# A change to a kernel

A Trainium2 kernel in raw Bass. Each change is traced through the code before it is run; then its result is given, and at the end why.

## The inputs

From the reference program:

~~~python
D_MODEL = 1024
BATCH = 1
SEQ = 256
DEPTH = 2
N_MIXERS = 2
N_LAYERS_A = (DEPTH + 1) // 2
N_LAYERS_B = DEPTH // 2
A_HEADS = 4
A_QK_DIM = D_MODEL // (2 * A_HEADS)
A_V_DIM = D_MODEL // A_HEADS
A_CHUNK = 128
A_HQ = A_HEADS * A_QK_DIM
A_HV = A_HEADS * A_V_DIM
A_IN_COLS = 2 * A_HQ + 2 * A_HV + 2 * A_HEADS
B_HEADS = 8
B_HEAD_DIM = D_MODEL // (2 * B_HEADS)
B_V_DIM = 2 * B_HEAD_DIM
B_ROT_DIM = B_HEAD_DIM // 4
ROPE_THETA = 500000.0
Q_BLOCK = 128
B_IN_COLS = 3 * D_MODEL
N_EXPERTS = 16
N_GROUPS = 4
EXPERTS_PER_GROUP = N_EXPERTS // N_GROUPS
TOP_K = 2
D_EXPERT = 512
MOE_BLOCK = 128
EPS = 1e-6
RW_HEADS = 8
RW_HEAD = 64
RW_DIM = RW_HEADS * RW_HEAD
RW_LORA_W = 64
RW_LORA_A = 64
RW_LORA_G = 128
RW_SPLITS = [RW_DIM, 2 * RW_DIM, 3 * RW_DIM, 3 * RW_DIM + RW_LORA_W,
             3 * RW_DIM + RW_LORA_W + RW_LORA_A]
SG_GROUPS = 4
SG_CHUNK = 128
SG_GROUP_DIM = 128
SG_DIM = SG_GROUPS * SG_GROUP_DIM
AB_IN_DIM = AB_SHIFT_DIM + 2 * SG_DIM
MLA_HEADS = 16
def setup_inputs(seed=0):
    out = dict(first_inputs(seed))
    for name, value in second_inputs(seed + 1).items():
        if name != "x":
            out[name + "_2"] = value
    return out
def setup_inputs(seed=0):
    import zlib
    import numpy as np
    out = dict(_drawn_inputs(seed))
    spreads = {}
    factors = {'a_h_norm': 3.146,
     'b_q_norm': 5.425,
     'b_k_norm': 7.773,
     'b_lam_k1': 2.699,
     'b_lam_k2': 3.351,
     'b_o_norm': 3.678,
     'rw_w2_2': 8.0,
     'rw_a0_2': 2.877,
     'rw_k_k_2': 8.0,
     'rw_k_a_2': 4.887,
     'rw_gn_g_2': 8.0,
     'rw_gn_b_2': 7.707,
     'sg_ln_g_2': 8.0,
     'sg_ln_b_2': 8.0,
     'sg_b_2': 2.749,
     'mla_q_norm_2': 8.0,
     'mla_kv_norm_2': 8.0,
     'moe_b_group_2': 8.0,
     'moe_b_expert_2': 8.0}
    for name, (base, spread) in spreads.items():
        noise = np.random.default_rng([zlib.crc32(name.encode()), seed]).standard_normal(out[name].shape)
        drawn = base * np.exp(spread * noise) if base else spread * noise
        out[name] = jnp.asarray(drawn.astype(out[name].dtype))
    for name, factor in factors.items():
        out[name] = (out[name] * factor).astype(out[name].dtype)
    return out
~~~

## The kernel

This version passes the check below. Parts that the changes do not touch are left out, as marked.

~~~python
from contextlib import ExitStack, contextmanager
import math
import numpy as np
import concourse.bass as bass
from concourse import mybir
F32 = mybir.dt.float32
I32 = mybir.dt.int32
ALU = mybir.AluOpType
ACT = mybir.ActivationFunctionType
AX_X = mybir.AxisListType.X
P = 128
D = 1024
KT = D // P
S = 256
TT = S // P
RING = 6
# ... lines 17 to 26 left out
NEG = -1e30
RC = 32
# ... lines 29 to 35 stand in the diff
    c = {}
    c["ident"] = np.eye(P)
# ... lines 38 to 42 left out
    c["iota"] = np.broadcast_to(np.arange(S)[None, :], (P, S))
# ... lines 44 to 78 left out
    names, at, parts = {}, 0, []
# ... lines 80 to 117 left out
def linker(eng, sem):
    count = [0]
    def link(ins):
        count[0] += 1
        ins.then_inc(sem, 1)
        eng.wait_ge(sem, count[0])
    return link
def marker(eng, sem):
# ... lines 126 to 130 left out
    def need(mark_no):
        eng.wait_ge(sem, mark_no)
# ... lines 133 to 135 left out
class Chip:
    def __init__(self, nc, t, ctx, cnames):
# ... lines 138 to 145 left out
        self.PS = ctx.enter_context(nc.psum_tensor("PS", [P, 8, BANK], F32))
# ... lines 147 to 161 left out
        self.slot_loaded = [ctx.enter_context(nc.semaphore(f"slot_loaded{i}")) for i in range(RING)]
        self.slot_free = [ctx.enter_context(nc.semaphore(f"slot_free{i}")) for i in range(RING)]
        self.plan = []
# ... lines 165 to 170 stand in the diff
        return self.vec[:, at + j:at + j + w]
    def const(self, name):
        at, w = self.cnames[name]
        return self.consts[:, at:at + w]
    def row(self, name, j=0, w=None):
        at, ww = RCOL[name]
        w = ww if w is None else w
        return self.t["rows"][0:1, at + j:at + j + w].to_broadcast([P, w])
    def unit(self, u):
        _, a, b = self.plan[u].shape
        return self.ring[:, u % RING, 0:a * b].rearrange("p (a b) -> p a b", b=b)
    def loaded(self, eng, u):
        eng.wait_ge(self.slot_loaded[u % RING], 16 * (u // RING + 1))
# ... lines 184 to 190 stand in the diff
        sp.dma_start(self.unit(v), self.plan[v]).then_inc(self.slot_loaded[v % RING], 16)
    def spare(self, i):
        x, at = self.spare_plan[self.spare_used][i]
        _, a, b = x.shape
        return self.big[:, 2 * BUF * at:2 * BUF * at + a * b].rearrange("p (a b) -> p a b", b=b)
    def load_spare(self, sp, i):
# ... lines 197 to 202 stand in the diff
def w_units(w, widths=None):
    k, n = w.shape
    v = w.rearrange("(k p) n -> p k n", p=P)
    out, at = [], 0
# ... lines 207 to 212 left out
def project(C, tag, tiles, units, evict, on="act", nb=4, loads=(), late={}, late_evict=None,
            vector=None, vector_end=None, scalar_at={}, tensor_at={}, tensor_end=None, vector_at={}):
    nc = C.nc
    u0 = C.used
    last_of = {}
    for i, (u, _, _, _) in enumerate(tiles):
        if u is not None:
            last_of[u] = i
    with stage(nc, tag, "chain summed evicted late_evicted aside reply landed") as (
            block, chain, summed, evicted, late_evicted, aside, reply, landed):
        @block.sync
# ... lines 224 to 229 stand in the diff
        def gone(eng, i):
            if i in late:
                eng.wait_ge(late_evicted, sum(j in late for j in range(i + 1)))
            else:
                eng.wait_ge(evicted, sum(j not in late for j in range(i + 1)))
# ... lines 235 to 253 left out
        def evictions(eng):
            link = linker(eng, chain)
            for i, (u, _, M, N) in enumerate(tiles):
# ... lines 257 to 262 left out
                eng.wait_ge(summed, i + 1)
                if u is not None and last_of[u] == i:
                    eng.sem_inc(C.freed(u0 + u), 1)
                evict(eng, i, C.PS[0:M, i % nb, 0:N]).then_inc(evicted, 1)
# ... lines 267 to 276 left out
        if late or vector:
            @block.vector
            def _(dve):
# ... lines 280 to 282 left out
                for i in sorted(late):
                    dve.wait_ge(summed, i + 1)
                    late_evict(link, i, C.PS[0:tiles[i][2], i % nb, 0:tiles[i][3]]).then_inc(late_evicted, 1)
# ... lines 286 to 288 left out
def cm_tiles(C, u, x, cols=None, m=P, kt=KT, at=0):
# ... lines 290 to 293 left out
def tm_tiles(C, u, x, kt=KT, cols=slice(None)):
# ... lines 295 to 297 left out
def norm(C, tag, src, groups, per, mat, n, eps, sq, out, post=None, affine=None, center=None, floor=None,
# ... lines 299 to 301 left out
    src, sq = v(src), v(sq)
    x = src if center is None else v(center)
    gb = min(2, groups)
    banks = groups // gb
    by_root = floor is not None
    step = 2
    steps = per * gb // step
    with stage(nc, tag, "chain made mean_sum centered squared square_sum logged root scaled landed") as (
# ... lines 310 to 320 stand in the diff
                    sp.wait_ge(landed, 16 * len(loads))
        @block.vector
        def _(dve):
            link = linker(dve, chain)
            if before is not None:
# ... lines 326 to 354 left out
        def _(act):
            for b in range(banks):
                for i in range(steps):
# ... lines 358 to 362 left out
                    nc.scalar.activation(sq[:, j:j + step, :], x[:, j:j + step, :], ACT.Square).then_inc(squared, 1)
# ... lines 364 to 400 left out
def modulated_norm(C, tag, gain, shift, scale, loads=(), before=None, ahead=()):
# ... lines 402 to 409 left out
def layer_norm(C, tag, src, g, b, loads=(), before=None, ahead=()):
    norm(C, tag, src, 1, KT, C.ones[:, :], D, LN_EPS_COL, C.B[1], C.B[3][:, 0:S].unsqueeze(1),
         affine=(C.X[:, :, :], g, b), center=C.B[2], loads=loads, before=before, ahead=ahead)
ADA_BANK = 7
def ada_unit(C, pe, at, u, last_u=23):
# ... lines 415 to 426 left out
        last = C.nc.vector.tensor_scalar(acc, w[:, k, :], c, None, ALU.mult) if k == 0 else \
# ... lines 428 to 433 left out
        last = C.nc.tensor.matmul(C.PS[:, bank, at + j:at + j + 1], fold[:, j * P:(j + 1) * P], C.ones[:, 0:1],
                                  start=True, stop=True)
# ... lines 436 to 440 left out
def begin(C):
# ... lines 442 to 448 left out
    with stage(nc, "begin", names) as (block, chain, small_in, x_in, cleared, silu, windowed, squared, square_sum, logged,
# ... lines 450 to 466 left out
        def _(act):
# ... lines 468 to 478 left out
            nc.scalar.copy(rows, C.PS[:, ADA_BANK, :]).then_inc(taken, 1)
# ... lines 480 to 483 left out
        def _(pe):
# ... lines 485 to 494 left out
            pe.wait_ge(taken, 1)
# ... lines 496 to 499 left out
        def _(dve):
# ... lines 501 to 520 left out
            dve.sem_inc(modulated, 1)
# ... lines 522 to 524 left out
def add_residual(C, gate):
    def evict(dve, i, ps):
        return C.nc.vector.scalar_tensor_tensor(C.X[:, i, :], ps, gate[:, i:i + 1], C.X[:, i, :], ALU.mult, ALU.add)
    return evict
def add_alpha(C, dst):
    def evict(dve, i, ps):
        return C.nc.vector.scalar_tensor_tensor(dst[:, i, :], C.X[:, i, :], ALPHA, ps, ALU.mult, ALU.add)
    return evict
def attention(C, tag, items, scale, causal, maps, scores, values, combine, buf, mask):
# ... lines 534 to 537 left out
    E = [buf[:, i * W:(i + 1) * W].rearrange("p (m k) -> p m k", m=maps) for i in range(4)]
    at = 4 * W
# ... lines 540 to 545 left out
    ahead = len(first)
    bank = lambda i, w0, w1: C.PS[:, first[i % ahead]:first[i % ahead] + maps, w0:w1]
    with stage(nc, tag, "chain scored limit expd probs transposed probs_T pv_done out") as (
            block, chain, scored, limit, expd, probs, transposed, probs_T, pv_done, out):
        @block.tensor
        def _(pe):
            for i in range(n + 4):
                if i < n:
                    h, qb = items[i]
                    if i >= ahead:
                        pe.wait_ge(expd, i - ahead + 1)
                    for m in range(maps):
                        pairs = scores(h, m, qb, nks[i])
# ... lines 559 to 658 left out
def mlstm(C):
# ... lines 660 to 663 left out
    NUM = tiles3(C.B[3])
# ... lines 665 to 672 left out
    at = [i for i, x in enumerate(ML_UNITS) if x == "w"]
    tiles = cm_tiles(C, at[0], C.H) + cm_tiles(C, at[1], C.H) + tm_tiles(C, at[2], C.H) + tm_tiles(C, at[3], C.H) \
        + cm_tiles(C, at[4], C.H) + cm_tiles(C, at[5], C.H) \
        + [(None, [(wg[:, k, 4 * g:4 * g + 4], C.H[:, k, :]) for k in range(KT)], 4, S) for g in range(2)]
    def evict(act, i, ps):
# ... lines 678 to 689 left out
    def fold(dve, link, evicted, aside, reply, landed):
        for n, at in enumerate(fold_at):
            link(ada_fold(C, dve, link, at, FOLD[n]))
            dve.sem_inc(C.freed(at), 1)
            dve.sem_inc(aside, 1)
# ... lines 695 to 704 left out
    with stage(nc, "ml_gate", "chain abs_z log1p u_ready u_T rows_taken rows_T") as (
            block, chain, abs_z, log1p, u_ready, u_T, rows_taken, rows_T):
        @block.vector
        def _(dve):
# ... lines 709 to 711 left out
            dve.sem_inc(abs_z, 1)
# ... lines 713 to 716 left out
            dve.sem_inc(u_ready, 1)
# ... lines 718 to 720 left out
            dve.sem_inc(u_ready, 1)
# ... lines 722 to 752 left out
    with stage(nc, "ml_mix", "chain bcast clamped expd scored weighted summed taken") as (
            block, chain, bcast, clamped, expd, scored, weighted, summed, taken):
        @block.tensor
        def _(pe):
# ... lines 757 to 762 left out
            def sums(h):
                pe.wait_ge(weighted, h + 1)
                if h:
                    pe.wait_ge(taken, h)
# ... lines 767 to 781 left out
        def _(dve):
# ... lines 783 to 798 left out
            def divide(h):
# ... lines 800 to 806 left out
                dve.sem_inc(taken, 1)
# ... lines 808 to 832 left out
    tiles = cm_tiles(C, 0, NUM) + cm_tiles(C, 1, NUM)
# ... lines 834 to 838 left out
def diff_attention(C):
# ... lines 840 to 849 left out
    at = [i for i, x in enumerate(DA_UNITS) if x == "w"]
    tiles = sum([cm_tiles(C, u, C.H) for u in at[0:4]], []) + tm_tiles(C, at[4], C.H) + tm_tiles(C, at[5], C.H)
    fold_at = [C.used + i for i, x in enumerate(DA_UNITS) if x == "a"]
    HELD = [C.B[8][:, i * 512:(i + 1) * 512] for i in range(4)]
    def evict(act, i, ps):
# ... lines 855 to 864 left out
    def tables(dve, link, aside):
# ... lines 866 to 878 left out
        dve.sem_inc(aside, 1)
# ... lines 880 to 894 left out
    with ExitStack() as held:
# ... lines 896 to 898 left out
        def square(c):
# ... lines 900 to 939 left out
        def vector_part(dve, link, evicted, aside, reply, landed):
            dve.wait_ge(landed, 16 * len(diff_attention_loads(C)))
            tables(dve, link, aside)
            for n in range(4):
                link(ada_fold(C, dve, link, fold_at[n], HELD[n]))
                dve.sem_inc(C.freed(fold_at[n]), 1)
                dve.sem_inc(folded, 1)
# ... lines 947 to 972 left out
    at = [i for i, x in enumerate(DA_OUT_UNITS) if x == "w"]
    fold_out = [C.used + i for i, x in enumerate(DA_OUT_UNITS) if x == "a"]
    LAST = [C.B[0][:, i * 512:(i + 1) * 512] for i in range(4)]
    def fold_one(n):
        def f(dve, link, aside, reply):
            link(ada_fold(C, dve, link, fold_out[n], LAST[n]))
            dve.sem_inc(C.freed(fold_out[n]), 1)
            dve.sem_inc(aside, 1)
# ... lines 981 to 992 left out
def mla_loads(C):
    m = C.B[9]
    return [(m[:, 0:P], C.const("rot_m")), (m[:, P:2 * P], C.const("causal_add")), (m[:, 256:512], C.const("cos_m")),
            (m[:, 512:768], C.const("sin_m"))]
def mla(C):
# ... lines 998 to 1001 left out
    CQ, CKV = tiles3(C.B[5], 0, 2), tiles3(C.B[5], 2, 2)
# ... lines 1003 to 1008 left out
    tiles = cm_tiles(C, 0, C.X) + cm_tiles(C, 1, C.X, m=96)
    def evict(act, i, ps):
# ... lines 1011 to 1017 stand in the diff
            nc.vector.scalar_tensor_tensor(both[:, j, :], both[:, j, :], w, R[:, j // 2, :], ALU.mult, ALU.mult)
    both = tiles3(C.B[5], 0, 4)
# ... lines 1020 to 1023 left out
    tiles = cm_tiles(C, 0, CQ, m=96, kt=2)
# ... lines 1025 to 1039 left out
    def evict(act, i, ps):
# ... lines 1041 to 1048 left out
    T = tiles3(C.B[7])
    order = sorted(late)
# ... lines 1051 to 1071 left out
    T = tiles3(C.B[0])
    project(C, "mla_out", cm_tiles(C, 0, O) + cm_tiles(C, 1, O), 2, add_alpha(C, T), on="dve",
            loads=cross_attention_loads(C))
# ... lines 1075 to 1077 left out
def cross_attention(C, tag, src, gain, bias):
    nc = C.nc
    M = tiles3(C.B[5])
# ... lines 1081 to 1083 left out
    tiles = cm_tiles(C, 0, M) + cm_tiles(C, 1, M) + tm_tiles(C, 2, M) + tm_tiles(C, 3, M)
    first_q = len(tiles)
    tiles += cm_tiles(C, 4, C.X) + cm_tiles(C, 5, C.X)
    def evict(act, i, ps):
# ... lines 1088 to 1093 left out
    cen, sq, r = tiles3(C.B[6]), tiles3(C.B[7]), C.B[8][:, 0:S]
    means, squares = C.PS[:, 4, 0:S], C.PS[:, 5, 0:S]
    with ExitStack() as held:
# ... lines 1097 to 1119 left out
        def act_squares(act, aside, evicted):
            for j in range(0, KT, 2):
                act.wait_ge(centered, j // 2 + 1)
                nc.scalar.activation(sq[:, j:j + 2, :], cen[:, j:j + 2, :], ACT.Square).then_inc(squared, 1)
# ... lines 1124 to 1141 left out
    T = tiles3(C.B[0])
# ... lines 1143 to 1146 left out
        self.E, self.cap = E, CAP
# ... lines 1148 to 1152 left out
        self.yg = b[:, 1024:2048]
        self.gT = b[:, 2048:2048 + S]
# ... lines 1155 to 1162 left out
        self.rank = C.route[:, 0:2 * w].rearrange("p (t e) -> p t e", t=TT)
        self.gate = C.route[:, 2 * w:4 * w].rearrange("p (t e) -> p t e", t=TT)
        self.iota = C.route[:, 136:136 + S]
        self.left = C.left[0:1, 0:32]
        self.order = C.left[0:1, 32:32 + E - FIXED]
# ... lines 1168 to 1190 left out
def route(C, tag, M, X, hier, ahead):
    nc = C.nc
    E, G = M.E, 4
# ... lines 1194 to 1201 left out
        at = o[0]
# ... lines 1203 to 1206 left out
    pair = take(24)
# ... lines 1208 to 1212 left out
    with stage(nc, tag, "chain logits sig chosen ranks ex") as (block, chain, logits, sig, chosen, ranks, ex):
# ... lines 1214 to 1252 left out
        def _(dve):
# ... lines 1254 to 1284 left out
            if hier:
                link(nc.vector.tensor_reduce(s2, mk, AX_X, ALU.max))
                link(nc.vector.tensor_tensor(ghot_in[:, 8:10], s2, s1, ALU.subtract))
                dve.sem_inc(ex, 1)
            pick_first(nc, link, mk, iota1, h2, tmp, mx, sh)
            link(nc.vector.tensor_tensor(sel, h1, h2, ALU.add))
            dve.sem_inc(chosen, 1)
# ... lines 1292 to 1311 left out
            rank = M.rank[:, :, 0:E]
            link(nc.vector.scalar_tensor_tensor(tmp, C.PS[:, 2, 0:128].rearrange("p (t n) -> p t n", t=TT)[:, :, 0:E], 1.0,
                                                sel, ALU.add, ALU.mult))
            link(nc.vector.tensor_scalar(rank, tmp, -1.0, None, ALU.add))
            nc.vector.tensor_copy(M.count, C.PS[0:1, 3, 0:E])
def order_experts(C, M, link):
# ... lines 1318 to 1324 stand in the diff
    iota = M.iota[0:1, :]
    nc.vector.memset(M.slots[:, 0:FIXED], float(CAP))
# ... lines 1327 to 1333 stand in the diff
    link(nc.vector.tensor_scalar(M.slots[:, FIXED:E], rank, 2 * M.wide - FIXED - 0.5, float(CAP - NARROW), ALU.is_lt, ALU.mult))
    link(nc.vector.tensor_scalar(M.slots[:, FIXED:E], M.slots[:, FIXED:E], float(NARROW), None, ALU.add))
def list_left(C, M, link):
    nc, E = C.nc, M.E
    n = 3 * E
    o1 = lambda i: M.list_row[:, i * 96:i * 96 + n]
    live, before, key, one, first = (o1(i) for i in range(5))
    square = M.list_row[:, 660:660 + MAXLEFT * n // 2].rearrange("o (i j) -> o i j", j=n)
    r3 = lambda x: x.rearrange("p (b e) -> p b e", b=3)
    for i in range(3):
        nc.vector.tensor_scalar(r3(first)[:, i, :], M.slots, float(i * CAP), None, ALU.add)
        nc.vector.tensor_copy(r3(key)[:, i, :], M.iota[0:1, 0:E])
    link(nc.vector.memset(one, 1.0))
    link(nc.vector.tensor_tensor(r3(live), M.count.unsqueeze(1).to_broadcast([1, 3, E]), r3(first), ALU.is_gt))
    link(nc.vector.tensor_tensor_scan(before, one, live, 0.0, ALU.mult, ALU.add))
    link(nc.vector.tensor_copy(M.left[:, 0:1], before[:, n - 1:n]))
    link(nc.vector.tensor_tensor(before, before, live, ALU.mult))
    lst = M.list_row[:, 512:512 + 2 * MAXLEFT]
    m = MAXLEFT // 2
    inner = lambda x: x.unsqueeze(1).to_broadcast([1, m, n])
    for part in range(2):
        place = M.iota[0:1, part * m + 1:part * m + m + 1].unsqueeze(2).to_broadcast([1, m, n])
        for i, x in enumerate((key, first)):
            link(nc.vector.tensor_tensor(square, inner(before), place, ALU.is_equal))
            link(nc.vector.tensor_tensor(square, square, inner(x), ALU.mult))
            link(nc.vector.tensor_reduce(lst[:, i * MAXLEFT + part * m:i * MAXLEFT + part * m + m], square, AX_X, ALU.add))
    link(nc.vector.tensor_copy(M.left[:, 1:1 + 2 * MAXLEFT], lst))
def build_pick(nc, M, es, wide, done):
    n = CAP if wide else NARROW
    for tt in range(TT):
        for x in range(2):
            col = bass.ds(es[x], 1)
            c = slice(n * x, n * x + n)
            nc.vector.tensor_scalar(M.pick[:, tt, c], M.iota[:, 0:n], M.rank[:, tt, col], None, ALU.is_equal)
            if wide:
                last = nc.vector.tensor_scalar(M.pick_w[:, tt, c], M.iota[:, 0:n], M.rank[:, tt, col], M.gate[:, tt, col],
                                               ALU.is_equal, ALU.mult)
            else:
                last = nc.vector.tensor_scalar(M.pick_w[:, tt, :].rearrange("p (h c) -> p h c", h=2)[:, :, c],
                                               M.iota[:, 0:n].unsqueeze(1).to_broadcast([P, 2, n]),
                                               M.rank[:, tt, col], M.gate[:, tt, col], ALU.is_equal, ALU.mult)
    last.then_inc(done, 1)
def gather(C, M, w, done, rows=None):
# ... lines 1377 to 1383 left out
        last = nc.tensor.transpose(C.PS[0:rows, 3, tt * P:(tt + 1) * P], M.pick_w[:, tt, 0:rows], C.ident[:, :])
    last.then_inc(done, 1)
def take_gathered(C, M, w, done, rows=None):
# ... lines 1387 to 1391 left out
def row_product(C, x, ws, bank, col=slice(None), ks=None):
# ... lines 1393 to 1400 left out
def gather_narrow(C, M, done):
    nc = C.nc
    for k in range(KT):
        for tt in range(TT):
            nc.tensor.matmul(C.PS[:, 0, 64 * k:64 * k + 64], M.htok[:, tt, k * P:(k + 1) * P], M.pick[:, tt, 0:64],
                             start=(tt == 0), stop=(tt == 1))
    for tt in range(TT):
        last = nc.tensor.transpose(C.PS[:, 1, tt * P:(tt + 1) * P], M.pick_w[:, tt, :], C.ident[:, :])
    last.then_inc(done, 1)
def take_narrow(C, M, done):
    nc = C.nc
    nc.scalar.copy(M.xg[:, :, 0:64], C.PS[:, 0, :].rearrange("p (k c) -> p k c", c=64))
    nc.scalar.copy(M.gT_next, C.PS[:, 1, 0:S]).then_inc(done, 1)
# ... lines 1414 to 1455 left out
        last = nc.tensor.transpose(C.PS[:, bank, f * P:f * P + w], M.act[0:w, f * P:(f + 1) * P], C.ident[0:w, 0:w])
# ... lines 1457 to 1461 left out
        last = nc.tensor.matmul(C.PS[:, bank, j * S:(j + 1) * S], M.yg[0:w, d * P:(d + 1) * P], gT[0:w, :],
                                start=True, stop=True)
# ... lines 1464 to 1468 left out
def experts(C, tag, M, sources, halves, left, left_gate, left_up):
    nc = C.nc
    E, u0, WIDE = M.E, C.used, M.wide
    pairs = E // 2
    ringed = 6 * pairs - 3
# ... lines 1474 to 1478 left out
    with stage(nc, tag, names) as (block, picked, gathered, taken, first_done, gate_done, up_done, silu_done, act_ready, act_turned,
# ... lines 1480 to 1482 left out
                                   left_scattered, left_added):
        def blocks(eng, body):
            eng.wait_ge(listed, 1)
            count = eng.value_load(M.left[0:1, 0:1], min_val=0, max_val=MAXLEFT)
            with eng.If(count > 0):
                with eng.Fori(0, count) as n:
                    body(n)
        def entry(eng, at, n, top):
# ... lines 1491 to 1508 stand in the diff
            return n is None and base == 0
        def place(n, base, j):
            return u0 + j if opening(n, base) else u0 + 3 + j
        def weights(n, base, j):
            return C.spare(j - 3) if opening(n, base) and j > 2 else C.unit(place(n, base, j))
        def free(eng, n, base, j):
            if not opening(n, base) or j < 3:
# ... lines 1516 to 1533 stand in the diff
                sp.wait_ge(left_down_done, n + 1)
# ... lines 1535 to 1541 stand in the diff
                pe.wait_ge(y_taken, times(n, base, 2, 2))
                pe.wait_ge(added, times(n, base, 4, 1))
                if not wide:
                    scatter_narrow(C, M, scattered)
                    return
                for q in range(4):
                    if q == 3:
                        pe.wait_ge(added, times(n, base, 4, 2))
                    scatter_quarter(C, M, q, P, SB[q], M.gT).then_inc(scattered, 1)
            def pair(n, base, wide, wide_before, wide_after):
                def arrived(j):
                    for x in (j, j + 1):
                        if not opening(n, base):
                            u = u0 + x - 3
                            pe.wait_ge(C.slot_loaded[u % RING], times(n, base, 16, 16 * (u // RING + 1)))
# ... lines 1557 to 1560 left out
                pe.wait_ge(taken, times(n, base, 1, 1))
# ... lines 1562 to 1579 left out
                    row_product(C, M.xg, second, 3).then_inc(up_done, 1)
                else:
# ... lines 1582 to 1588 stand in the diff
                else:
                    pe.wait_ge(added, times(n, base, 4, 2))
                    for b in range(2):
                        last = nc.tensor.transpose(C.PS[:, 4, b * P:(b + 1) * P], M.act[:, b * P:(b + 1) * P], C.ident[:, :])
                    last.then_inc(act_turned, 1)
                if wide_after is not None:
                    pe.wait_ge(picked, times(n, base, 1, 2))
                    if wide_after:
                        gather(C, M, P, gathered)
                    else:
                        gather_narrow(C, M, gathered)
                pe.wait_ge(actT_ready, times(n, base, 1, 1))
                pe.wait_ge(added, times(n, base, 4, 4 if wide else 3))
                arrived(4)
                if wide:
                    for half in range(2):
                        row_product(C, M.actT, down, 5 + half, slice(half * 512, (half + 1) * 512)).then_inc(down_done, 1)
# ... lines 1606 to 1619 stand in the diff
                gather(C, M, 64, left_gathered, P)
                pe.wait_ge(left_taken, n + 1)
# ... lines 1622 to 1641 left out
                for d in range(4):
                    for s in range(2):
                        last = nc.tensor.matmul(C.PS[:, 2 * s + d // 2, (d % 2) * S:(d % 2 + 1) * S],
# ... lines 1645 to 1650 stand in the diff
                act.wait_ge(first_done if halves else gate_done, times(n, base, 1, 1))
                for j in range(2):
                    free(act, n, base, j)
                if halves:
                    act.wait_ge(gate_done, times(n, base, 1, 1))
                w = 512 if wide else S
                nc.scalar.activation(M.sil[:, 0:w], C.PS[:, 2, 0:w], ACT.Silu).then_inc(silu_done, 1)
                act.wait_ge(act_turned, times(n, base, 1, 1))
                if wide:
                    nc.scalar.copy(M.actT, C.PS[:, 4, :].rearrange("p (f c) -> p f c", c=P)).then_inc(actT_ready, 1)
                else:
                    turned = C.PS[:, 4, 0:S].rearrange("p (f h c) -> p h f c", f=2, h=2)
                    for h in range(2):
                        for f in range(2):
                            last = nc.scalar.copy(M.actT_narrow[sides[h]].rearrange("p (a f) c -> p f a c", f=2)[:, f],
                                                  turned[sides[f], h])
                    last.then_inc(actT_ready, 1)
                if wide_after is None:
                    act.wait_ge(scattered, times(n, base, 4, 4))
                else:
                    act.wait_ge(gathered, times(n, base, 1, 2))
                nc.scalar.copy(M.gT, M.gT_next).then_inc(gT_moved, 1)
                act.wait_ge(gT_moved, times(n, base, 1, 1))
                if wide_after:
                    take_gathered(C, M, P, taken)
                elif wide_after is not None:
                    take_narrow(C, M, taken)
                if wide:
                    for half in range(2):
                        act.wait_ge(down_done, times(n, base, 2, half + 1))
                        if half:
                            for j in range(4, 6):
                                free(act, n, base, j)
                        nc.scalar.copy(M.yg[:, half * 512:(half + 1) * 512], C.PS[:, 5 + half, :]).then_inc(y_taken, 1)
                else:
                    act.wait_ge(down_done, times(n, base, 2, 2))
# ... lines 1687 to 1697 stand in the diff
                act.wait_ge(left_gate_done, 2 * n + 1)
                nc.scalar.activation(M.sil[:, 0:S], C.PS[:, 2, 0:S], ACT.Silu).then_inc(left_silu_done, 1)
                act.wait_ge(left_act_turned, n + 1)
                nc.scalar.copy(M.actT.rearrange("p (s t) c -> p s t c", s=2)[:, :, :, 0:64],
# ... lines 1702 to 1715 stand in the diff
                dve.wait_ge(up_done, times(n, base, 1, 1))
                for j in range(2, 4):
                    free(dve, n, base, j)
                if wide:
                    nc.vector.tensor_tensor(act_columns(M, slice(0, P)), hidden(M.sil), hidden(C.PS[:, 3, :]),
                                            ALU.mult).then_inc(act_ready, 1)
# ... lines 1722 to 1728 stand in the diff
                    if wide:
                        accumulate(C, M, q, SB[q], added)
                    else:
                        accumulate_narrow(C, M, q, added)
# ... lines 1733 to 1749 stand in the diff
                for tt in range(TT):
                    col = bass.ds(e, 1)
                    want = M.iota[:, bass.ds(first, 64)]
                    nc.vector.tensor_scalar(M.pick[:, tt, 0:64], want, M.rank[:, tt, col], None, ALU.is_equal)
                    for s in range(2):
                        last = nc.vector.tensor_scalar(M.pick_w[:, tt, sides[s]], want, M.rank[:, tt, col], M.gate[:, tt, col],
                                                       ALU.is_equal, ALU.mult)
                last.then_inc(left_picked, 1)
                dve.wait_ge(left_silu_done, n + 1)
                dve.wait_ge(left_gate_done, 2 * n + 2)
                nc.vector.tensor_tensor(M.act[:, 0:S], M.sil[:, 0:S], C.PS[:, 3, 0:S], ALU.mult).then_inc(left_act_ready, 1)
# ... lines 1761 to 1767 stand in the diff
    return w.rearrange("e (p k) n -> e p k n", p=P)
def by_blocks(w):
# ... lines 1770 to 1776 left out
    M = Moe(C, 16)
# ... lines 1778 to 1780 left out
    both = M.ow_gu.rearrange("p (k n) -> p k n", k=KT)
# ... lines 1782 to 1788 left out
def moe2(C, tag, l):
    t = C.t
    M = Moe(C, 32)
# ... lines 1792 to 1797 left out
    T = M.yacc
# ... lines 1799 to 1811 left out
def mixer_ab(C, close):
# ... lines 1813 to 1815 left out
    PR = C.big[:, 0:14 * S].rearrange("p (j t) -> p j t", t=S)
# ... lines 1817 to 1828 left out
    tiles = cm_tiles(C, 0, C.X) + tm_tiles(C, 1, C.X) + cm_tiles(C, 2, C.X)
# ... lines 1830 to 1835 left out
    def evict(act, i, ps):
# ... lines 1837 to 1865 left out
        both = lambda x: x.unsqueeze(1).to_broadcast([P, TT, 512])
# ... lines 1867 to 1894 left out
    tiles = [(None, [(w2[0:64, j * P:(j + 1) * P], PR[0:64, 12, :])], P, S) for j in range(4)] \
        + [(None, [(w2[64:128, j * P:(j + 1) * P], PR[64:128, 12, :])], P, S) for j in range(4)] \
        + [(None, [(g2[:, j * P:(j + 1) * P], PR[:, 13, :])], P, S) for j in range(4)]
    def evict(act, i, ps):
# ... lines 1899 to 1904 left out
    K2, E = half(B[6], 0), half(B[6], 1)
# ... lines 1906 to 1996 left out
    with stage(nc, "rw_tri", names) as (block, chain, product, ut, um, ot, w_begun, nt, mb, mk, squared, taken, applied, grown,
# ... lines 1998 to 2000 left out
        def _(pe):
            def products(tb, b, lhs, rhs):
                tc = slice(tb * P, (tb + 1) * P)
                for j in range(4):
                    for g in range(2):
                        rw, pair = rows[4 * g + j]
# ... lines 2007 to 2015 left out
            def squares(tb, n):
                for g in range(2):
# ... lines 2018 to 2020 left out
                    else:
                        pe.wait_ge(taken, 10 * tb + 4 * n - 2 + 2 * g)
# ... lines 2023 to 2027 left out
            def applications(tb, n):
                for g in range(2):
                    pe.wait_ge(taken, 10 * tb + (9 + g if n == 2 else 4 * n + 1 + 2 * g))
# ... lines 2031 to 2081 left out
        def _(dve):
            mark, need = marker(dve, chain)
            for tb in range(TT):
# ... lines 2085 to 2109 left out
                for g in range(2):
# ... lines 2111 to 2117 left out
                    dve.sem_inc(finished, 1)
# ... lines 2119 to 2125 left out
        def _(act):
            for tb in range(TT):
                for n in range(3):
                    for g in range(2):
                        act.wait_ge(squared, 6 * tb + 2 * n + g + 1)
                        nc.scalar.copy(UM[:, hs[g], :], bank(bk(tb, 0) + g)).then_inc(taken, 1)
                        if n == 0:
                            act.wait_ge(w_begun, 2 * tb + g + 1)
                        if n < 2:
                            nc.scalar.copy(UT[:, hs[g], :], bank(bk(tb, 2) + g)).then_inc(taken, 1)
# ... lines 2136 to 2268 left out
    T = tiles3(B[0])
    project(C, "ab_out", cm_tiles(C, 0, MIX) + cm_tiles(C, 1, MIX), 2, add_alpha(C, T), on="dve",
# ... lines 2271 to 2280 stand in the diff
    ada = iter(w_units(t["w_ada"][0]) + w_units(t["w_ada"][1]))
    plan += [next(ada) for _ in range(FIRST)]
    for l in range(2):
        if l == 0:
            plan += mixed(ML_UNITS, iter(w_units(t["a_w_in"][:, 0:3072]))) + w_units(t["a_w_out"])
        else:
            plan += mixed(DA_UNITS, iter(w_units(t["b_w_in"]))) + mixed(DA_OUT_UNITS, iter(w_units(t["b_w_out"])))
        gu, dn = moe1_rows(t, l)
        plan += experts_of((gu[:, :, 0:4, :], gu[:, :, 4:8, :], dn), 16, (1, 2, 0))
    for l in range(2):
        if l == 0:
            w = w_units(t["ab_w_in_2"], [512, 512, 512, 256, 512, 512])
            plan += w[4:6] + w[3:4] + w[0:3] + w_units(t["ab_w_out_2"])
        else:
            w = t["mla_w_in_2"]
            plan += w_units(w[:, 0:512]) + [w.rearrange("(k p) n -> p k n", p=P)[:, :, 448:544]]
# ... lines 2297 to 2307 stand in the diff
            mod = C.mod[:, 48 * l:48 * l + 48]
            if l:
                modulated_norm(C, f"n1_{l}", C.v("norm1", 8 * l, 8), mod[:, 0:8], mod[:, 8:16], (), close)
            (mlstm, diff_attention)[l](C)
            modulated_norm(C, f"n2_{l}", C.v("norm2", 8 * l, 8), mod[:, 24:32], mod[:, 32:40], ahead=(0, 1))
            close = moe1(C, f"moe1_{l}", l)
        for l in range(2):
            gb = lambda n: (C.v(f"ln{n}_g_2", 8 * l, 8), C.v(f"ln{n}_b_2", 8 * l, 8))
            T = mla(C) if l else mixer_ab(C, close)
# ... lines 2317 to 2323 stand in the diff
            def _(sp):
                sp.dma_start(out, C.X[:, :, :]).then_inc(stored, 16)
                sp.wait_ge(stored, 16)
def column(a):
    return np.ascontiguousarray(np.asarray(a, np.float32).reshape(-1, P).T)
# ... lines 2329 to 2378 left out
~~~

## The check

Each version is built for the chip and then run in the instruction-level simulator with its race detector on. The run must end, and the outputs must be finite and agree with the reference within bounds. A version can fail by a data race, a semaphore race, a deadlock, NaN or inf, wrong values, a read of memory that it has not written, or a refusal by the build. The simulator fills memory that was never written with NaN and refuses most reads of bytes that still belong to an earlier tile.

## Change 1, to the kernel above

~~~diff
--- before.py
+++ after.py
@@ -29,7 +29,7 @@
 EPS_COL, LN_EPS_COL, GN_EPS_COL, ONE_COL, WARM_COL = 26, 27, 28, 29, 30
 CAP = 64
 NARROW = 32
-FIXED = 4
+FIXED = 2
 MAXLEFT = 14
 def shape_constants():
     p = np.arange(P)
@@ -165,6 +165,8 @@
         self.used = 0
         self.spare_loaded = [ctx.enter_context(nc.semaphore(f"spare_loaded{i}")) for i in range(3)]
         self.spare_plan = []
+        self.dynamic = set()
+        self.pending = []
         self.spare_used = 0
     def v(self, name, j=0, w=1):
         at, _ = VCOL[name]
@@ -184,7 +186,7 @@
     def freed(self, u):
         return self.slot_free[u % RING]
     def load(self, sp, v):
-        if v >= len(self.plan):
+        if v >= len(self.plan) or v in self.dynamic:
             return
         if v >= RING:
             sp.wait_ge(self.slot_free[v % RING], v // RING)
@@ -197,6 +199,10 @@
         sp.dma_start(self.spare(i), self.spare_plan[self.spare_used][i][0]).then_inc(self.spare_loaded[i], 16)
     def spare_in(self, eng, i):
         eng.wait_ge(self.spare_loaded[i], 16 * (self.spare_used + 1))
+    def catch_up(self, sp, most=RING):
+        for v in self.pending[:most]:
+            self.load(sp, v)
+        self.pending = self.pending[most:]
     def refill(self, sp, u0, n):
         for u in range(u0, u0 + n):
             self.load(sp, u + RING)
@@ -224,6 +230,7 @@
         def _(sp):
             for dst, src in loads:
                 sp.dma_start(dst, src).then_inc(landed, 16)
+            C.catch_up(sp)
             C.refill(sp, u0, units)
             if loads:
                 sp.wait_ge(landed, 16 * len(loads))
@@ -310,11 +317,12 @@
             block, chain, made, mean_sum, centered, squared, square_sum, logged, root, scaled, landed):
         view = lambda b0: C.PS[:, b0:b0 + banks, :].rearrange("p b (h t) -> p (b h) t", t=S)
         sums, means = view(0), view(4)
-        if loads or ahead:
+        if loads or ahead or C.pending:
             @block.sync
             def _(sp):
                 for dst, s in loads:
                     sp.dma_start(dst, s).then_inc(landed, 16)
+                C.catch_up(sp, 2)
                 for i in ahead:
                     C.load_spare(sp, i)
                 if loads:
@@ -1011,7 +1019,7 @@
         if i < 4:
             return nc.scalar.copy((CQ if i < 2 else CKV)[:, i % 2, :], ps)
         return nc.scalar.copy(kpe[0:96, :], ps)
-    project(C, "mla_in", tiles, 2, evict)
+    project(C, "mla_in", tiles, 2, evict, loads=mla_loads(C))
     def post(link, b):
         for j in range(4):
             w = C.v("mla_q_norm_2" if j < 2 else "mla_kv_norm_2", j % 2)
@@ -1318,7 +1326,7 @@
     nc, E = C.nc, M.E
     n = E - FIXED
     row = lambda at, w: M.list_row[:, at:at + w]
-    key, rank, order, square = row(600, E), row(640, n), row(680, n), row(800, n * n)
+    key, rank, order, at, square = row(600, E), row(640, n), row(680, n), row(720, n), row(800, n * n)
     sq = square.rearrange("o (i j) -> o i j", i=n)
     inner = lambda x: x.unsqueeze(1).to_broadcast([1, n, n])
     outer = lambda x: x.unsqueeze(2).to_broadcast([1, n, n])
@@ -1327,7 +1335,9 @@
     link(nc.vector.scalar_tensor_tensor(key, M.count, 64.0, iota[:, 0:E], ALU.mult, ALU.subtract))
     link(nc.vector.tensor_tensor(sq, inner(key[:, FIXED:E]), outer(key[:, FIXED:E]), ALU.is_gt))
     link(nc.vector.tensor_reduce(rank, sq, AX_X, ALU.add))
-    link(nc.vector.tensor_tensor(sq, inner(rank), outer(iota[:, 0:n]), ALU.is_equal))
+    link(nc.vector.tensor_scalar(at, rank, n - 2.5, float(-n), ALU.is_gt, ALU.mult))
+    link(nc.vector.scalar_tensor_tensor(at, rank, 2.0, at, ALU.add, ALU.add))
+    link(nc.vector.tensor_tensor(sq, inner(at), outer(iota[:, 0:n]), ALU.is_equal))
     link(nc.vector.tensor_tensor(sq, sq, inner(iota[:, FIXED:E]), ALU.mult))
     link(nc.vector.tensor_reduce(order, sq, AX_X, ALU.add))
     link(nc.vector.tensor_copy(M.order, order))
@@ -1491,18 +1501,20 @@
             return eng.value_load(M.left[0:1, bass.ds(n + at, 1)], min_val=0, max_val=top)
         def pair_experts(eng, at, top):
             return [eng.value_load(M.order[0:1, bass.ds(at + x, 1)], min_val=0, max_val=top) for x in range(2)]
-        def wide_pairs(eng, body):
-            body(None, 0, True, True, True)
-            if WIDE > 3:
-                with eng.Fori(0, WIDE - 2) as n:
-                    body(n, 1, True, True, True)
-            else:
-                body(None, 1, True, True, True)
-            body(None, WIDE - 1, True, True, False)
-        def narrow_pairs(eng, body):
-            with eng.Fori(0, pairs - WIDE - 2) as n:
-                body(n, WIDE + 1, False, False, False)
-            body(None, pairs - 1, False, False, None)
+        def main_pairs(eng, body, listing=None):
+            body(None, 0, True, None, False)
+            body(None, 1, False, True, True)
+            body(None, 2, True, False, True)
+            for p in range(3, WIDE):
+                body(None, p, True, True, True)
+            if listing:
+                listing()
+            body(None, WIDE, True, True, False)
+            body(None, WIDE + 1, False, True, False)
+            if pairs - 2 > WIDE + 2:
+                with eng.Fori(0, pairs - WIDE - 4) as n:
+                    body(n, WIDE + 2, False, False, False)
+            body(None, pairs - 2, False, False, None)
         def times(n, base, k, add):
             return k * base + add if n is None else n * k + (k * base + add)
         def opening(n, base):
@@ -1516,18 +1528,16 @@
                 eng.sem_inc(C.freed(place(n, base, j)), 1)
         @block.sync
         def _(sp):
-            for j in range(3):
-                C.load(sp, u0 + RING + j)
-            sp.wait_ge(ordered, 1)
-            with sp.Fori(0, pairs - 2) as i:
+            def pair(i):
                 es = pair_experts(sp, 2 * i, E - 1)
                 for j in range(6):
-                    v = u0 + RING + 3 + j
+                    v = u0 + 3 + j
                     src = sources[j // 2](es[j % 2])
                     sp.wait_ge(C.slot_free[v % RING], i + v // RING)
                     sp.dma_start(C.unit(v), src).then_inc(C.slot_loaded[v % RING], 16)
-            for j in range(1, 3):
-                C.loaded(sp, u0 + ringed - j)
+            sp.wait_ge(ordered, 1)
+            with sp.Fori(0, pairs - 2) as i:
+                pair(i)
             def left_over(n):
                 e = entry(sp, 1, n, E - 1)
                 parts = [(dst, src(e)) for dst, src in left]
@@ -1535,7 +1545,9 @@
                 for (dst, src), landed in zip(parts, (left_gate_in, left_up_in, left_down_in)):
                     sp.dma_start(dst, src).then_inc(landed, 16)
             blocks(sp, left_over)
-            C.refill(sp, u0 + ringed - RING, RING)
+            pair(pairs - 2)
+            C.pending = list(range(u0 + ringed, u0 + ringed + RING))
+            C.catch_up(sp, 2)
         @block.tensor
         def _(pe):
             def scatter(n, base, wide):
@@ -1582,7 +1594,8 @@
                     narrow_hidden(C, M, first, 2, 0, range(KT)).then_inc(gate_done, 1)
                     arrived(2)
                     narrow_hidden(C, M, second, 3, 0, range(KT)).then_inc(up_done, 1)
-                scatter(n, base, wide_before)
+                if wide_before is not None:
+                    scatter(n, base, wide_before)
                 pe.wait_ge(act_ready, times(n, base, 1, 1))
                 if wide:
                     turn_act(C, M, P, 4).then_inc(act_turned, 1)
@@ -1606,14 +1619,11 @@
                 else:
                     narrow_down(C, M, down, 5).then_inc(down_done, 2)
             pe.sem_inc(left_down_done, 1)
+            pe.sem_inc(scattered, 4)
             pe.wait_ge(picked, 1)
             gather(C, M, P, gathered)
-            wide_pairs(pe, pair)
-            pair(None, WIDE, False, True, False)
-            narrow_pairs(pe, pair)
-            scatter(None, pairs, False)
-            pe.wait_ge(taken, pairs)
-            pe.wait_ge(added, 4 * pairs + 5)
+            main_pairs(pe, pair)
+            scatter(None, pairs - 1, False)
             def left_over(n):
                 pe.wait_ge(left_added, n + 1)
                 pe.wait_ge(left_picked, n + 1)
@@ -1645,6 +1655,10 @@
                                                 M.yg[sides[s], d * P:(d + 1) * P], M.gT_next[sides[s], :], start=True, stop=True)
                 last.then_inc(left_scattered, 1)
             blocks(pe, left_over)
+            pe.wait_ge(picked, pairs)
+            gather_narrow(C, M, gathered)
+            pair(None, pairs - 1, False, None, None)
+            scatter(None, pairs, False)
         @block.scalar
         def _(act):
             def pair(n, base, wide, wide_before, wide_after):
@@ -1687,11 +1701,10 @@
                     for j in range(4, 6):
                         free(act, n, base, j)
                     nc.scalar.copy(M.yg[:, 0:512], C.PS[:, 5, :]).then_inc(y_taken, 2)
+            act.sem_inc(y_taken, 2)
             act.wait_ge(gathered, 1)
             take_gathered(C, M, P, taken)
-            wide_pairs(act, pair)
-            pair(None, WIDE, False, True, False)
-            narrow_pairs(act, pair)
+            main_pairs(act, pair)
             def left_over(n):
                 act.wait_ge(left_gathered, n + 1)
                 take_gathered(C, M, 64, left_taken, P)
@@ -1702,14 +1715,17 @@
                                C.PS[:, 4, 0:S].rearrange("p (t s c) -> p s t c", t=2, s=2)).then_inc(left_actT_ready, 1)
                 act.wait_ge(left_down_done, n + 2)
                 nc.scalar.copy(M.yg[:, 0:512], C.PS[:, 5, :]).then_inc(left_y_taken, 1)
-            act.wait_ge(scattered, 4 * pairs + 4)
+            act.wait_ge(scattered, 4 * pairs)
             blocks(act, left_over)
+            act.wait_ge(gathered, pairs)
+            take_narrow(C, M, taken)
+            pair(None, pairs - 1, False, None, None)
         @block.vector
         def _(dve):
             link = linker(dve, chain)
             def pair(n, base, wide, wide_before, wide_after):
                 if wide_after is not None:
-                    es = (2, 3) if opening(n, base) else pair_experts(dve, times(n, base, 2, -2), E - 1)
+                    es = pair_experts(dve, times(n, base, 2, 0), E - 1)
                     dve.wait_ge(gathered, times(n, base, 1, 1))
                     build_pick(nc, M, es, wide_after, picked)
                 dve.wait_ge(silu_done, times(n, base, 1, 1))
@@ -1722,7 +1738,8 @@
                 else:
                     nc.vector.tensor_tensor(M.act[:, 0:S].rearrange("s (f p) -> s p f", f=4), hidden(M.sil[:, 0:S]),
                                             hidden(C.PS[:, 3, 0:S]), ALU.mult).then_inc(act_ready, 1)
-                add(n, base, wide_before)
+                if wide_before is not None:
+                    add(n, base, wide_before)
             def add(n, base, wide):
                 for q in range(4):
                     dve.wait_ge(scattered, times(n, base, 4, q + 1))
@@ -1733,17 +1750,15 @@
             build_pick(nc, M, (0, 1), True, picked)
             order_experts(C, M, link)
             dve.sem_inc(ordered, 1)
-            nc.vector.memset(M.gT, 0.0).then_inc(y_taken, 1)
-            nc.vector.memset(M.yg, 0.0).then_inc(y_taken, 1)
+            dve.sem_inc(added, 4)
             nc.vector.memset(M.yacc, 0.0).then_inc(added, 1)
-            wide_pairs(dve, pair)
-            pair(None, WIDE, False, True, False)
-            list_left(C, M, link)
-            dve.sem_inc(listed, 1)
-            narrow_pairs(dve, pair)
-            add(None, pairs, False)
-            dve.wait_ge(added, 4 * pairs + 5)
-            dve.wait_ge(gathered, pairs)
+            def listing():
+                list_left(C, M, link)
+                dve.sem_inc(listed, 1)
+            main_pairs(dve, pair, listing)
+            add(None, pairs - 1, False)
+            dve.wait_ge(added, 4 * pairs + 1)
+            dve.wait_ge(gathered, pairs - 1)
             dve.sem_inc(left_added, 1)
             def left_over(n):
                 e, first = entry(dve, 1, n, E - 1), entry(dve, 1 + MAXLEFT, n, S - 64)
@@ -1761,7 +1776,11 @@
                 dve.wait_ge(left_scattered, n + 1)
                 y = M.yacc.rearrange("p j t -> p (j t)")
                 nc.vector.tensor_tensor(y, y, C.PS[:, 0:4, :].rearrange("p b n -> p (b n)"), ALU.add).then_inc(left_added, 1)
+                dve.wait_ge(left_added, n + 2)
             blocks(dve, left_over)
+            build_pick(nc, M, pair_experts(dve, 2 * (pairs - 2), E - 1), False, picked)
+            pair(None, pairs - 1, False, None, None)
+            add(None, pairs, False)
     C.used += ringed
     C.spare_used += 1
 def by_rows(w):
@@ -2271,10 +2290,11 @@
             loads=cross_attention_loads(C))
     return T
 def weight_plan(t):
-    plan, spare = [], []
+    plan, spare, dynamic = [], [], set()
     def experts_of(parts, n, buffers):
         units = [w for e in range(0, n, 2) for x in parts for w in (x[e], x[e + 1])]
         spare.append(list(zip(units[3:6], buffers)))
+        dynamic.update(range(len(plan) + 3, len(plan) + len(units) - 3))
         return units[0:3] + units[6:]
     def mixed(order, w):
         return [next(w if x == "w" else ada) for x in order]
@@ -2297,11 +2317,11 @@
             plan += w_units(t["mla_wq_b_2"]) + w_units(t["mla_wkv_b_2"]) + w_units(t["mla_w_out_2"])
         plan += w_units(t["xa_wkv_2"][l]) + w_units(t["xa_wq_2"][l]) + w_units(t["xa_wo_2"][l])
         plan += experts_of(moe2_rows(t, l), 32, (2, 0, 1))
-    return plan, spare
+    return plan, spare, dynamic
 def two_blocks(nc, t, cnames, out):
     with ExitStack() as ctx:
         C = Chip(nc, t, ctx, cnames)
-        C.plan, C.spare_plan = weight_plan(t)
+        C.plan, C.spare_plan, C.dynamic = weight_plan(t)
         begin(C)
         close = None
         for l in range(2):
@@ -2317,7 +2337,7 @@
             T = cross_attention(C, f"xa{l}", T, *gb(1))
             layer_norm(C, f"ln2_{l}", T, *gb(2), moe2_loads(C, l), ahead=(0,))
             T, last = moe2(C, f"moe2_{l}", l)
-            layer_norm(C, f"ln3_{l}", T, *gb(3), () if l else mla_loads(C), last)
+            layer_norm(C, f"ln3_{l}", T, *gb(3), (), last)
         assert C.used == len(C.plan)
         with stage(nc, "end", "stored") as (block, stored):
             @block.sync
~~~

### Trace

1. Hunks in order.
- FIXED 4→2: widths of `M.order`, `M.slots[:, FIXED:E]`, and `n` in `order_experts`.
- `dynamic`, `pending`, `load`, `catch_up`: which plan units are skipped or deferred; `slot_free`, `slot_loaded`.
- `project` and `norm` sync blocks: catch-up loads.
- `mla_in` takes `mla_loads`, and the last `layer_norm` hunk drops them: B[9].
- `order_experts`: new `at` row at `list_row` 720, new permutation.
- `main_pairs` replaces `wide_pairs`/`narrow_pairs`: sequence wide, narrow, wide, …
- sync: every pair load is dynamic, and the last pair loads after the leftovers.
- tensor: `wide_before` None skips the scatter; `pe.sem_inc(scattered, 4)`; last pair after the leftovers.
- scalar and vector: same shape, with `y_taken` +2 and `added` +4 by `sem_inc`, zero memsets of `gT` and `yg` gone.
- `weight_plan`: returns `dynamic`.

2. Does the permutation match the slots? For E=16, n=14. Rank r < 12 gives at = r+2; r=12 gives 12+2-14 = 0; r=13 gives 1. So order[0:2] holds the two least loaded experts and order[2:] the rest in rank order. Pair p takes order[2p-2], order[2p-1]. Wide pairs are 0, 2, 3..WIDE, so the nonfixed wide experts have ranks 0..2·WIDE-3. The slot test `rank < 2 * M.wide - FIXED - 0.5` gives ranks 0..2·WIDE-3. They agree. Keys are distinct through the iota term.

3. Do the rows overlap for E=32? key 600–632, rank 640–670, order 680–710, at 720–750, square 800–1700: disjoint. `M.order` ends at column 62 of `C.left`. The allocations of `list_row` and `C.left` are left out, so their room cannot be checked. The in-place `at` instruction has equal input and output, and each step is linked.

4. Ring counting. `dynamic` covers u0+3 to u0+6·pairs-4, which is u0+ringed-1. Sync trip i=0 loads v=u0+3+j waiting `slot_free >= v // RING`; trip i loads pair i+1 with `i + v // RING`. The last call, `pair(pairs - 2)`, loads pair pairs-1. The opening pair uses u0..u0+2 from earlier refills and three spares. `pending` then holds the next six units, loaded 2 by `catch_up(sp, 2)`, the rest by a later norm or project. Each goes through `load`, with its own free count. No unit is loaded twice.

5. Semaphore bases. Old pair 0 gave `scattered` 4, and the two memsets gave `y_taken` 2; the yacc memset and four adds gave `added` 5. Now the three `sem_inc` calls supply 4, 2 and 4, and the memset supplies 1. Pair 1's scatter waits for `y_taken` 2·1+2=4: 2 plus pair 0's 2. It waits for `added` 5: 4 plus the yacc memset, so the accumulator is zeroed before any `accumulate`. Pair 0's `added >= 4` before its down product is met by the `sem_inc`, with no earlier scatter to protect. Counts hold, also at `4 * pairs` for the scalar engine after `scatter(None, pairs - 1)`.

6. Tail. After the leftovers the vector engine picks pair pairs-1, making `picked` = pairs; tensor waits `picked, pairs`, gathers, making `gathered` = pairs; scalar takes, making `taken` = pairs, and pair pairs-1 waits `taken` pairs-1+1. The leftovers' last add is ordered by the new `left_added` wait on the vector engine. No cycle is seen.

7. Which (wide, before, after) combinations are new? Formerly wide pairs always had `wide_before` True. Now `body(None, 2, True, False, True)` is a wide pair that scatters a narrow one. Which PSUM banks does that narrow scatter hold while the wide body proceeds? `scatter_narrow` itself is left out, but its banks can be bounded. The accumulator has 8·256 = 2048 fp32 columns per partition, four banks of 512, and `scatter_narrow(C, M, scattered)` is issued whole, with no `added` wait between quarters as the wide branch has at q == 3. So it needs four banks live. Banks 2 and 3 hold this pair's gate and up products: `silu_done` and `act_ready` are not awaited before the scatter. The four therefore come from {0, 1, 4, 5, 6, 7}.

8. The narrow branch shows the same thing from its guards: it waits `added, 4p+2` (one quarter added) before transposing into bank 4, and `4p+3` (two quarters) before `narrow_down(…, 5)`. This fits quarter 0 in bank 4 and quarter 1 in bank 5. If bank 4 were not used, one of banks 0 and 1 would have to be.

9. Does the wide branch carry any such guard? Pair 2 on the tensor engine, by hand:
- `scatter(None, 2, False)` waits `y_taken` 6 and `added` 9, then writes the narrow quarters; `scattered` goes 8→12.
- `pe.wait_ge(act_ready, 3)`.
- `turn_act(C, M, P, 4)` writes bank 4, no `added` wait.
- `pe.wait_ge(picked, 4)`, then `gather(C, M, P, gathered)`, whose transposes write bank 3, the rest of its banks partly left out.
- only afterwards `pe.wait_ge(added, 12)` ahead of banks 5 and 6.

10. Vector engine in pair 2: `build_pick` (`picked` 4), waits for silu and up, the `act_ready` multiply, and only then `add(None, 2, False)`: wait `scattered` 9, `accumulate_narrow` q=0, `added` 10. So `act_ready` = 3 fires before quarter 0 is read, and the tensor engine needs nothing more to overwrite bank 4. Could another chain close it? `picked` 4 is earlier still. The `added` 9 wait covers pair 1's adds, not these. Scalar's `actT_ready` follows `act_turned`, so it is later than the overwrite. Nothing orders the turn's write with the vector read of bank 4.

11. Does the alternative placement rescue it? With bank 0 or 1 in place of 4, the wide gather into the low banks waits only for `picked` and meets the same unread scatter. The Trainium skill's PSUM page says a TensorE write and a VectorE read of one bank and quadrant at once is a collision that the hardware does not arbitrate, so even disjoint columns would not help. In the old sequence a wide pair followed only a wide one, whose `SB[q]` scatter had been laid out around this turn.

12. Remaining place: `mla_loads` into B[9] during `mla_in`. Printed destinations CQ and CKV lie in B[5]; `kpe` is left out. The sync block waits `landed` before the stage closes, so readers in later stages are ordered.

13. Weighing. Order, ring and counts close; room in `list_row` and `C.left` stays unseen. The wide body after a narrow pair is met in the first MoE, at pair 2, on every schedule that reaches it, and the race detector should report bank 4 written by tensor while vector's accumulate of quarter 0 is unordered. Corrupted sums would be only its consequence. Expected result: a data race in PSUM.

Verdict before the run: it fails with a data race (chance of passing: 12 in 100).

### Result

The version failed with a data race.

~~~text
PsumBankConflict: PSUM bank conflict (core 0): DVE READ(PS) and the earlier PE WRITE(PS) both use PSUM bank 4, partitions 0-31, and nothing orders them: the earlier instruction is PE instruction #632 and engine DVE is only synchronized with PE instructions through #623.
Prior Instruction I-1949 :  PE Matmult out=[dt.float32@PS_set+2432:[[4096, 128], [1, 128]]] in=[dt.float32@ident_set:[[128, 128], [1, 128]], dt.float32@act_rows_set+384:[[512, 128], [1, 128]]] start_tensor_calc=True stop_tensor_calc=True is_transpose=True tile_size=(128, 128) tile_position=(0, 0)  update:S[moe1_0e_act_turned]++1
Current Instruction I-3102 : DVE TensorTensor wait:S[moe1_0e_scattered]>=9 out=[dt.float32@scratch_set+14336:[[20480, 128], [1, 512]]] in=[dt.float32@scratch_set+14336:[[20480, 128], [1, 512]], dt.float32@PS_set+2048:[[4096, 128], [1, 512]]] op=AluOpType.add  update:S[moe1_0e_added]++1
~~~

## Trying a fix

Steps 8 to 10 found this fault. PE #632 is the last transpose of pair 2's `turn_act(C, M, P, 4)`; the DVE read, `scattered` 9, is quarter 0 in bank 4. The wide branch lacks the narrow branch's wait for one quarter; pair 2 first makes it follow a narrow one.

~~~diff
--- before.py
+++ after.py
@@ -1599,4 +1599,6 @@
                 pe.wait_ge(act_ready, times(n, base, 1, 1))
                 if wide:
+                    if wide_before is False:
+                        pe.wait_ge(added, times(n, base, 4, 2))
                     turn_act(C, M, P, 4).then_inc(act_turned, 1)
                 else:
~~~

For pair 2 the wait is `added` 10, which is quarter 0's own increment, so the turn follows the read. The vector engine reaches that add after `act_ready`, without needing the turn, so no cycle arises. Quarters 1 and 2, likely in banks 5 and 6, are covered by `added` 12. The wide gather likely keeps to banks 0, 1 and 3. The unseen helpers and the reworked tail, ring and `mla_in` loads, not yet reached, are the main risk. Chance of passing: 75 in 100.

The patched version passed the check.

The run confirms that ordering pair 2's turn after quarter 0's accumulate ends the race, and that the reordered pairs, the tail and the moved loads pass together in the simulator; none was tested alone, nor was the patched version run on a chip. It cures the fault by placing that turn, and what the tensor engine issues after it, behind the first accumulate of pair 2. The banks named for quarters 1 and 2 and for the wide gather were guesses at left-out lines.

## Why change 1 failed

The rule that decides is the checker's: TensorE writing and VectorE reading one bank and quadrant with nothing that orders them is a bank conflict; the Trainium skill's PSUM page says of the chip that the two at once are a collision that the hardware does not arbitrate. Before the change every wide pair had `wide_before` True, and the wide scatter holds its own `added` 4p+2 wait at `q == 3`. A chip could also overwrite quarter 0 before it is added, so harm is possible there (not run).

The trace in hindsight. The forecast was right, and steps 9 and 10 decided it; both hold.

Step 8 placed quarter 0 in bank 4 by inference from guards, since `scatter_narrow` is left out. The message confirms that bank. Quarter 1 in bank 5 stays likely. The room in `C.left` and `list_row`, and `kpe` in step 12, rested on left-out lines. The pass of the patched version shows no fault there in the simulator.

To carry over. When a software pipeline's pair types are reordered, list each new combination of previous and current type, and check that the reads of the previous type's PSUM banks are ordered before the current branch's writes to them, by a wait in that branch or by an earlier one that covers it. A guard kept inside one branch does not cover the other.
